# A change to a kernel

A Trainium2 kernel in raw Bass. Each change is traced through the code before it is run; then its result is given, and at the end why.

## The inputs

From the reference program:

~~~python
D_MODEL = 1024
BATCH = 1
SEQ = 512
DEPTH = 2
DEC_BATCH = 1
DEC_SEQ = 32
PAST_LEN = 256
CHUNK = 64
Q_BLOCK = 128
N_HEADS = 8
HEAD_DIM = 64
V_DIM = 2 * HEAD_DIM
ATTN_QK = N_HEADS * HEAD_DIM
ATTN_V = N_HEADS * V_DIM
D_LRU = D_MODEL
LRU_BLOCKS = 16
LRU_BW = D_LRU // LRU_BLOCKS
CONV_W = 4
LRU_C = 8.0
D_FF = 4 * D_MODEL
EPS = 1e-6
NEG = -1e30
IN_SIZES = (ATTN_QK, ATTN_QK, ATTN_QK, ATTN_QK, ATTN_V, D_LRU, D_LRU, D_MODEL, D_MODEL)
D_IN = 4 * ATTN_QK + ATTN_V + 2 * D_LRU + 2 * D_MODEL
kernel_name = "hybrid_diffattn_rglru_streaming_step"
_drawn_inputs = setup_inputs
def setup_inputs(seed: int = 0) -> dict:
    key = jax.random.key(seed)
    ks = jax.random.split(key, 32)
    f32 = jnp.float32
    nrm = lambda k, s, sc: jax.random.normal(k, s, f32) * sc
    gain = lambda k, s: 1.0 + 0.05 * jax.random.normal(k, s, f32)
    u = jax.random.uniform(ks[20], (DEPTH, D_LRU), f32, 0.9, 0.999)
    a_base = u ** (1.0 / LRU_C)
    lru_lambda = jnp.log(a_base) - jnp.log1p(-a_base)
    return {
        'x_prompt': nrm(ks[0], (BATCH, SEQ, D_MODEL), 1.0),
        'x_sample': nrm(ks[1], (DEC_BATCH, DEC_SEQ, D_MODEL), 1.0),
        'cache_k': nrm(ks[2], (DEPTH, DEC_BATCH, PAST_LEN, 2 * N_HEADS, HEAD_DIM), 1.0),
        'cache_v': nrm(ks[3], (DEPTH, DEC_BATCH, PAST_LEN, N_HEADS, V_DIM), 1.0),
        'state_conv': nrm(ks[4], (DEPTH, DEC_BATCH, CONV_W - 1, D_LRU), 1.0),
        'state_lru': nrm(ks[5], (DEPTH, DEC_BATCH, D_LRU), 0.5),
        'w_in': nrm(ks[6], (DEPTH, D_MODEL, D_IN), D_MODEL ** -0.5),
        'lambda_q1': nrm(ks[7], (DEPTH, HEAD_DIM), 0.1),
        'lambda_k1': nrm(ks[8], (DEPTH, HEAD_DIM), 0.1),
        'lambda_q2': nrm(ks[9], (DEPTH, HEAD_DIM), 0.1),
        'lambda_k2': nrm(ks[10], (DEPTH, HEAD_DIM), 0.1),
        'g_sub': gain(ks[11], (DEPTH, V_DIM)),
        'conv_w': nrm(ks[12], (DEPTH, CONV_W, D_LRU), CONV_W ** -0.5),
        'conv_b': nrm(ks[13], (DEPTH, D_LRU), 0.01),
        'w_rg': nrm(ks[14], (DEPTH, LRU_BLOCKS, LRU_BW, LRU_BW), LRU_BW ** -0.5),
        'b_rg': nrm(ks[15], (DEPTH, D_LRU), 0.01),
        'w_ig': nrm(ks[16], (DEPTH, LRU_BLOCKS, LRU_BW, LRU_BW), LRU_BW ** -0.5),
        'b_ig': nrm(ks[17], (DEPTH, D_LRU), 0.01),
        'lru_lambda': lru_lambda,
        'w_branch_attn': nrm(ks[18], (DEPTH, ATTN_V, D_MODEL), ATTN_V ** -0.5),
        'w_branch_lru': nrm(ks[19], (DEPTH, D_LRU, D_MODEL), D_LRU ** -0.5),
        'w_out': nrm(ks[21], (DEPTH, D_MODEL, D_MODEL), D_MODEL ** -0.5),
        'w_up': nrm(ks[22], (DEPTH, D_MODEL, D_FF), D_MODEL ** -0.5),
        'w_down': nrm(ks[23], (DEPTH, D_FF, D_MODEL), D_FF ** -0.5),
        'g_mix_pre': gain(ks[24], (DEPTH, D_MODEL)),
        'g_mix_post': gain(ks[25], (DEPTH, D_MODEL)),
        'g_mlp_pre': gain(ks[26], (DEPTH, D_MODEL)),
        'g_mlp_post': gain(ks[27], (DEPTH, D_MODEL)),
    }
def setup_inputs(seed=0):
    import zlib
    import numpy as np
    out = dict(_drawn_inputs(seed))
    spreads = {}
    factors = {'lambda_q2': 3.328, 'b_rg': 29.665, 'b_ig': 8.0}
    for name, (base, spread) in spreads.items():
        noise = np.random.default_rng([zlib.crc32(name.encode()), seed]).standard_normal(out[name].shape)
        drawn = base * np.exp(spread * noise) if base else spread * noise
        out[name] = __import__('jax').numpy.asarray(drawn.astype(out[name].dtype))
    for name, factor in factors.items():
        out[name] = (out[name] * factor).astype(out[name].dtype)
    return out
~~~

## The kernel

This version passes the check below. Parts that the changes do not touch are left out, as marked.

~~~python
import math
from contextlib import ExitStack
import concourse.bass as bass
from concourse import mybir
P = 128
ALU = mybir.AluOpType
ACT = mybir.ActivationFunctionType
F32 = mybir.dt.float32
F32R = mybir.dt.float32r
EPS = 1e-6
NHEAD = 8
HD = 64
# ... lines 13 to 15 left out
KT = 8
NS = 32
NP_ = 512
NT = NS + NP_
# ... lines 20 to 26 left out
WR = 4
TL = 144
T_GB, T_WA, T_WL, T_WO, T_MLP = 48, 56, 64, 72, 80
(R_GPRE, R_GPOST, R_MPRE, R_MPOST, R_CW, R_CB, R_BR, R_BI, R_LAM, R_SC, R_SL) = (0, 1, 2, 3, 4, 8, 9, 10, 11, 12, 15)
NEG_DIST = 2.6e32
HW = (288, 256)
HC = (slice(0, 288), slice(288, 544))
CHUNKS = ((0,), (1,), (2, 3), (4, 5), (6, 7))
def need(eng, sem, value, first=False):
    if first or isinstance(value, int) and value <= 0:
        return
    eng.wait_ge(sem, value)
# ... lines 39 to 45 left out
def hybrid_encoder(nc, A, out):
    DEPTH = A["w_in"].shape[0]
    with ExitStack() as ctx:
        base = (nc.sbuf_base + 31) // 32 * 32
        arena = {}
        def at(name, shape, dt, offset):
            size = 4
            for s in shape[1:]:
                size *= s
            assert offset + size <= nc.sbuf_usable_end, (name, offset + size)
            arena[name] = (offset, size)
            return nc.alloc_sbuf_tensor_at(name, shape, dt, offset=offset)
# ... lines 58 to 63 left out
        def sb(name, shape, dt=F32):
            size = 4
            for s in shape[1:]:
                size *= s
            return at(name, shape, dt, room(size))
        def sem(name):
            return ctx.enter_context(nc.semaphore(name))
        TILE = NT * 4
        X = sb("X", [P, KT, NT])
# ... lines 73 to 78 left out
        ident = sb("ident", [P, P])
        ones = sb("ones", [P, P])
        dist_p = sb("dist_p", [P, NP_])
        dist_s = sb("dist_s", [NS, NKS])
# ... lines 83 to 88 stand in the diff
        warm = sb("warm", [P, 1])
        rs_tok = sb("rs_tok", [P, 5])
        mx = sb("mx", [P, 2, 2])
        neg_mx = sb("neg_mx", [P, 2, 2])
        lsum = sb("lsum", [P, 2, 2])
        rl = sb("rl", [P, 2, 2])
# ... lines 95 to 99 left out
        H_AT = room(2 * KT * TILE)
        h_hi = at("h_hi", [P, KT, NT], F32R, H_AT)
        h_lo = at("h_lo", [P, KT, NT], F32R, H_AT + KT * TILE)
        l_hi = at("l_hi", [P, KT, NT], F32R, H_AT)
        m_hi = at("m_hi", [P, KT, NT], F32R, H_AT + KT * TILE)
        BIG = room(4 * KT * TILE)
# ... lines 106 to 139 left out
        acc_y = at("acc_y", [P, NT], F32, R_AT + TILE)
        sq = at("sq", [P, 2, NT], F32, R_AT + 2 * TILE)
        rn = at("rn", [P, NT], F32, R_AT + 4 * TILE)
        r2q = at("r2q", [P, NT], F32, R_AT + 5 * TILE)
        x_in = at("x_in", [P, 5, KT * P], F32, BIG)
        rows = at("rows", [32, KT * P], F32, BIG + 5 * 4096)
# ... lines 146 to 158 stand in the diff
            sem, ("x_turned", "par_turned", "par_step", "lam_step", "lam_act"))
        h_hi_ready, h_lo_ready, x_squared, x_summed, x_ssq, x_rs = map(
            sem, ("h_hi_ready", "h_lo_ready", "x_squared", "x_summed", "x_ssq", "x_rs"))
        y_squared, y_summed, y_ssq, y_rs, y_scaled, x_new = map(
            sem, ("y_squared", "y_summed", "y_ssq", "y_rs", "y_scaled", "x_new"))
        half_done, half_evacuated, first_halves_out, xsq_ready = map(
            sem, ("half_done", "half_evacuated", "first_halves_out", "xsq_ready"))
        rs_turned, rs_tok_ready = sem("rs_turned"), sem("rs_tok_ready")
        qk_hi_ready, qk_lo_ready, k_turned, k_staged = map(sem, ("qk_hi_ready", "qk_lo_ready", "k_turned", "k_staged"))
        v_bank_done, v_hi_ready, v_lo_ready = sem("v_bank_done"), sem("v_hi_ready"), sem("v_lo_ready")
        stored = [sem("stored0"), sem("stored1")]
        v_stored = sem("v_stored")
        past_landed, past_turned, pk_hi_ready, pk_lo_ready, pv_hi_ready, pv_lo_ready = map(
            sem, ("past_landed", "past_turned", "pk_hi_ready", "pk_lo_ready", "pv_hi_ready", "pv_lo_ready"))
        bias_ready, scores_done, biased, max_ready, exp_done, norm_step, p_ready = map(
            sem, ("bias_ready", "scores_done", "biased", "max_ready", "exp_done", "norm_step", "p_ready"))
        p_turned, pt_hi_ready, pt_lo_ready, pv_done, o_placed = map(
            sem, ("p_turned", "pt_hi_ready", "pt_lo_ready", "pv_done", "o_placed"))
        o_squared, o_ssq, o_rs, o_normed, o_hi_ready, o_lo_ready = map(
            sem, ("o_squared", "o_ssq", "o_rs", "o_normed", "o_hi_ready", "o_lo_ready"))
        wg_zero, wg_landed, hist_ready, conv_first, conv_step, gates_done, lru_act, lru_step = map(
            sem, ("wg_zero", "wg_landed", "hist_ready", "conv_first", "conv_step", "gates_done", "lru_act", "lru_step"))
        gelu_done, ga_done, gb_done, l_hi_ready, l_lo_ready, b_scaled, m_hi_ready, m_lo_ready = map(
            sem, ("gelu_done", "ga_done", "gb_done", "l_hi_ready", "l_lo_ready", "b_scaled", "m_hi_ready", "m_lo_ready"))
        relu2_done, u_hi_ready, u_lo_ready, f_scaled = map(sem, ("relu2_done", "u_hi_ready", "u_lo_ready", "f_scaled"))
        f_gained, half_trio = sem("f_gained"), sem("half_trio")
        out_turned, last_turned, last_placed, out_stored = map(sem, ("out_turned", "last_turned", "last_placed", "out_stored"))
        out_placed, out_placed_dve = sem("out_placed"), sem("out_placed_dve")
        last_stored = sem("last_stored")
        def own_wait(eng):
# ... lines 189 to 197 left out
        def pair_tile(l, p, i):
            n = TL * l + 12 * p + i
            if p == 0 and i < 4:
                return TileNo(n, i, (0, 1, 2, 4)[i], 0)
            hi = 2 if i == 5 else (i + p + (i > 5)) % 2
            return TileNo(n, i % WR, hi, n - (2 if i in (5, 6, 7) else 1))
        def out_tile(l, i):
            return TileNo(TL * l + T_WO + i, i % WR, deep=i > 5)
        def mlp_tile(l, c, later, j):
            return TileNo(TL * l + (T_MLP + 32 * c) + later + j, j, deep=True)
# ... lines 208 to 216 stand in the diff
            return 17 * l + 9 * s
        def halves(t):
            return t.rearrange("p (a b) -> p a b", a=2)
        def cols(g):
            return slice(0, P) if g == 0 else slice(NS + P * (g - 1), NS + P * g)
        def rr(p):
            return rr_end[:] if p == 3 else L[:, 2 * p + 2, :]
        def v_rows_at(p):
            return GA[:, 2 * p:2 * p + 2, :].rearrange("p a b -> p (a b)")[:, 0:4 * 256].rearrange("p (g c) -> p g c", g=4)
        def v_sample_at(p):
# ... lines 227 to 234 stand in the diff
            return columns("w_in", l, 4 * j + p if j < 4 else 16 + 8 * ((j - 4) // 2) + 2 * p + j % 2)
        o_turns = [(0,), (1, 2), (3,), (), (4,), (5, 6), (), (7,)]
# ... lines 237 to 247 stand in the diff
            def load_layer(l):
                def pair(p, first=0):
                    for j in range(first, 12):
                        load(TileNo(TL * l + 12 * p + j, j % WR), pair_source(l, p, j))
                pair(0, WR)
                with sp.Fori(1, 4) as p:
                    pair(p)
                for first, name, block in ((T_GB, "w_in", 48), (T_WA, "w_branch_attn", 0), (T_WL, "w_branch_lru", 0), (T_WO, "w_out", 0)):
                    with sp.Fori(0, KT // WR) as r:
                        for j in range(WR):
                            load(TileNo(TL * l + first + WR * r + j, j), columns(name, l, block + WR * r + j))
                for c in range(2):
                    with sp.Fori(0, 4) as r:
                        for j in range(WR):
                            load(mlp_tile(l, c, 4 * r, j), columns("w_up", l, 16 * c + 4 * r + j))
# ... lines 263 to 270 stand in the diff
                    for i in range(WR):
                        load(pair_tile(l + 1, 0, i), pair_source(l + 1, 0, i))
            for g in range(5):
                sp.wait_ge(out_placed, 2 * g + 2 if g < 3 else g + 4)
                need(sp, out_placed_dve, g - 2)
                to = out["y_sample"][0] if g == 0 else out["y_prompt"][0, P * (g - 1):P * g, :]
                sp.dma_start(to, y_out[0:NS if g == 0 else P, g, :, :].rearrange("p a b -> p (a b)")).then_inc(out_stored, 16)
            sp.wait_ge(out_stored, 16 * 5)
        @block.gpsimd
        def _(pool):
            pool.memset(ident[:], 0.0).then_inc(const_step, 1)
            pool.wait_ge(const_step, 1)
            pool.affine_select(out=ident[:], in_=ident[:], compare_op=ALU.not_equal, fill=1.0, base=0,
                               pattern=[[-1, P]], channel_multiplier=1).then_inc(ident_ready, 1)
            pool.iota(dist_p[:], [[-1, NP_]], base=NP_ - P, channel_multiplier=1,
# ... lines 286 to 291 stand in the diff
                    pool.dma_start(lq[:, l, j, :], A[name][l].partition_broadcast(P)).then_inc(lam_landed, 16)
                with nc.allow_non_contiguous_dma(reason="128 values"):
                    pool.dma_start(gs[:, l:l + 1], A["g_sub"][l].rearrange("(p o) -> p o", o=1)).then_inc(lam_landed, 16)
            def load_gate_weights(l, p):
# ... lines 296 to 299 left out
                for u in range(2):
                    for j, name in enumerate(("w_rg", "w_ig")):
                        for b in range(2):
                            pool.dma_start(w_gate[64 * b:64 * b + 64, u, j, 64 * b:64 * b + 64],
                                           A[name][l, 4 * p + 2 * u + b]).then_inc(wg_landed, 16)
            def load_past(l, p):
                g = 4 * l + p
                need(pool, past_turned, g, first=p == 0)
# ... lines 308 to 315 stand in the diff
                        :, :, P * p:P * p + P]).then_inc(past_landed, 16)
                pool.dma_start(pv_raw[:], A["cache_v"][l, 0].rearrange("(a t) h d -> t a (h d)", t=P)[
                    :, :, 256 * p:256 * p + 256]).then_inc(past_landed, 16)
            def past_lo(g):
                pool.wait_ge(pv_hi_ready, g + 1)
                pool.tensor_tensor(pv_lo[:], pv_raw[:], pv_hi[:].bitcast(F32), ALU.subtract).then_inc(pv_lo_ready, 1)
            def store_k(l, p, m):
# ... lines 323 to 328 left out
                pool.dma_start(out["sample_k"][l, 0].rearrange("t h d -> t (h d)")[:, c:c + P], stage[0:NS, m, 0, :]).then_inc(stored[m], 16)
# ... lines 330 to 378 left out
        def _(pe):
# ... lines 380 to 409 left out
            def x_sums(l, h, ks):
                for k in ks:
                    pe.wait_ge(xsq_ready, 10 * l + 5 * h + (1, 2, 3, 3, 4, 4, 5, 5)[k])
                    mm = half_sum(h, Y[:, k, HC[h]], k == 0, k == KT - 1)
                if ks[-1] == KT - 1:
                    mm.then_inc(x_ssq, 1)
# ... lines 416 to 421 stand in the diff
                for h in range(2):
                    for k in range(KT):
                        if h == 0 and k == 0:
                            tile_in(n)
# ... lines 426 to 437 left out
                        elif k == 0 and h == 0:
                            tile_in(n1)
                        mm = half_gemm(n1, H, 0, trio_bank(1, h), h, (k,))
                        if k == KT - 1:
# ... lines 442 to 452 stand in the diff
                            x_sums(l, 0, (2 * k, 2 * k + 1))
                        if h == 1 and S % 2 == 0 and k >= 5:
                            x_sums(l, 1, (2 * k - 10, 2 * k - 9))
# ... lines 456 to 592 left out
            def down_end(l):
# ... lines 594 to 601 left out
                tile_in(n1)
                half_gemm(n1, U_, 8, trio_bank(1, 0), 0, range(KT), first=False).then_inc(half_done, 1)
                half_gemm(n, U_, 0, trio_bank(1, 1), 1, range(0, 6), end=False)
                y_half_sum(l, 1, 0)
# ... lines 606 to 629 stand in the diff
                    g = 4 * l + p
                    n, n1, n2, n3 = (pair_tile(l, p, i) for i in range(4))
                    if p == 0:
                        trio(2 * l, (n, n1, n2))
# ... lines 634 to 726 left out
            pe.transpose(PX[:, 3, 0:P], last[:].rearrange("p l r k -> p (l r k)"), ident[:]).then_inc(last_turned, 1)
            for grp in range(5):
                for half in range(2):
                    pe.wait_ge(x_new, x_count(2 * DEPTH) + 5 * (grp > 2) + 3 + 2 * half)
# ... lines 731 to 740 left out
        def _(act):
            def split_hi(n, first=False):
                act.wait_ge(w_landed[n.slot], 4 * (n.value - n.slot) + 16)
                need(act, tile_done, n.held, first=first)
                act.activation(w_hi[:, n.hi, :, :], w_raw[:, n.slot, :, :], ACT.Copy).then_inc(w_hi_ready, 1)
# ... lines 746 to 755 stand in the diff
            def half_log(dst, ssq, value, done, h):
                act.wait_ge(ssq, value)
                act.activation(dst[:, HC[h]], PX[:, h, 0:HW[h]], ACT.Ln, scale=1.0 / (KT * P), bias=eps_col[:, 0:1]).then_inc(done, 1)
            def half_exp(dst, done, count, h):
                act.wait_ge(done, count)
                act.activation(dst[:, HC[h]], dst[:, HC[h]], ACT.Exp, scale=-0.5).then_inc(done, 1)
# ... lines 762 to 768 left out
            def x_square(l, k):
                if k == 0:
                    need(act, x_ssq, 3 * l, first=l == 0)
                    act.activation(acc_x[:], X[:, k, :], ACT.Square).then_inc(x_squared, 1)
                else:
                    if k > 2:
                        act.wait_ge(x_summed, 7 * l + k - 2)
                    act.activation(sq[:, k % 2, :], X[:, k, :], ACT.Square).then_inc(x_squared, 1)
            def mix_out(l, i, h=None):
# ... lines 778 to 787 left out
                if h is None:
                    act.activation(halves(to), proj(n), ACT.Square, scale=0.5).then_inc(y_squared, 1)
                    act.activation(halves(Y[:, i, :]), proj(n), ACT.Copy, scale=gain(l, i, R_GPOST)).then_inc(evacuated, 1)
                else:
                    o = trio_bank(n.slot % 2, h)
                    act.activation(to[:, HC[h]], o, ACT.Square, scale=0.5).then_inc(y_squared, 1)
                    act.activation(Y[:, i, HC[h]], o, ACT.Copy, scale=gain(l, i, R_GPOST)).then_inc(half_evacuated if h == 0 else evacuated, 1)
            def f_square(l, m, h=None):
# ... lines 796 to 804 left out
                act.activation(Y[:, m, c], Y[:, m, c], ACT.Copy, scale=gain(l, m, R_MPOST)).then_inc(f_gained, 1)
# ... lines 806 to 833 left out
            def qk_split(l, p, i):
                g = 4 * l + p
                act.wait_ge(evacuated, TL * l + 12 * p + i + 1)
                act.activation(qk_hi[:, i, :], T[:, i % 2, :], ACT.Copy).then_inc(qk_hi_ready, 1)
# ... lines 838 to 856 left out
            def exponents(l, p, s):
# ... lines 858 to 860 left out
                for m in range(2):
                    buf = s1[0:nr, s % 3, 0:w] if m == 0 else s2[0:nr, b, 0:w]
                    act.activation(buf, buf, ACT.Exp, bias=neg_mx[0:nr, b, m:m + 1], scale=SCALE,
                                   accum_out=lsum[0:nr, b, m:m + 1]).then_inc(exp_done, 1)
            def p_split(l, p, s):
# ... lines 866 to 869 left out
                act.activation(pt_hi[:, 0:nk, 0:w], PX[:, 2, 0:P * nk].rearrange("p (k c) -> p k c", c=P)[:, :, 0:w], ACT.Copy).then_inc(pt_hi_ready, 1)
            def place_o(l, p, s):
# ... lines 872 to 874 left out
                act.activation(O[:, 2 * p + u, c], PX[:, 3, 0:w], ACT.Copy).then_inc(o_placed, 1)
# ... lines 876 to 879 left out
            def gate_a(l, p, u):
                act.wait_ge(evacuated, TL * l + 12 * p + 10 + u + 1)
                act.activation(GA[:, 2 * p + u, :], T[:, u, :], ACT.Tanh, scale=0.5).then_inc(ga_done, 1)
            def conv_start(l, p, u):
# ... lines 884 to 887 left out
                act.activation(uc[:], U[:, u, 0:LW], ACT.Identity, scale=gain(l, f, R_CW), bias=gain(l, f, R_CB)).then_inc(conv_first, 1)
            def gate_acts(l, p, u):
# ... lines 890 to 894 left out
                for j, t in enumerate((tr, ti)):
                    act.activation(t[:].rearrange("p (a b) -> p a b", a=2), PX[:, 2 * j:2 * j + 2, 0:LH], ACT.Tanh, scale=0.5,
                                   bias=gain(l, f, R_BR + j)).then_inc(lru_act, 1)
                act.wait_ge(lru_act, 5 * g2 + 1)
                act.activation(aa[:], tr[:], ACT.Exp, scale=gain(l, f, R_LAM), bias=gain(l, f, R_LAM)).then_inc(lru_act, 1)
                act.wait_ge(lru_act, 5 * g2 + 3)
                act.activation(tr[:], tr[:], ACT.Tanh, scale=gain(l, f, R_LAM), bias=gain(l, f, R_LAM)).then_inc(lru_act, 1)
            def lru_root(l, p, u):
                g2 = 2 * (4 * l + p) + u
                act.wait_ge(lru_step, 12 * g2 + 2)
                act.activation(tm[:], tm[:], ACT.Sqrt, scale=-1.0).then_inc(lru_act, 1)
# ... lines 906 to 911 left out
            def sub_log(l, p, u):
# ... lines 913 to 915 left out
                act.activation(halves(rr(p)), PX[:, 2:4, 0:HT], ACT.Ln, scale=1.0 / VD, bias=eps_col[:, 0:1]).then_inc(o_rs, 1)
            def sub_exp(l, p, u):
                g2 = 2 * (4 * l + p) + u
                act.wait_ge(o_rs, 2 * g2 + 1)
                act.activation(rr(p), rr(p), ACT.Exp, scale=-0.5).then_inc(o_rs, 1)
            def up_four(l, c, r):
                first = isinstance(r, int) and c == 0
                for j in range(4):
# ... lines 924 to 931 left out
                    act.activation(u_hi[:, i, :], T[:, j % 2, :], ACT.Copy).then_inc(u_hi_ready, 1)
# ... lines 933 to 941 left out
            def down_end(l):
                split_hi(mlp_tile(l, 1, 28, 1))
                split_hi(mlp_tile(l, 1, 28, 2))
                split_hi(mlp_tile(l, 1, 28, 3))
                load_table(ACT.Ln)
                if l < DEPTH - 1:
                    split_hi(pair_tile(l + 1, 0, 0))
                f_square(l, 6)
# ... lines 950 to 978 stand in the diff
                N = TileNo(TL * l, 0)
                for p in range(4):
                    for i in range(5):
                        if p > 0 or i > 2:
                            split_hi(pair_tile(l, p, i + 1 if i < 4 else 6))
# ... lines 984 to 1034 left out
                for i in range(8):
# ... lines 1036 to 1048 left out
                    act.activation(GB[:, i, :], T[:, i % 2, :], ACT.Tanh, scale=0.5).then_inc(gb_done, 1)
# ... lines 1050 to 1058 left out
                    for f in o_turns[i]:
                        act.wait_ge(o_normed, 8 * l + f + 1)
                        act.activation(o_hi[:, f, :], O[:, f, :], ACT.Copy).then_inc(o_hi_ready, 1)
                with act.Fori(0, KT // 4) as r:
                    for j in range(4):
# ... lines 1064 to 1069 left out
                        act.activation(l_hi[:, i, :], L[:, i, :], ACT.Copy).then_inc(l_hi_ready, 1)
                with act.Fori(0, KT // 4) as r:
                    for j in range(4):
# ... lines 1073 to 1076 left out
                        act.activation(m_hi[:, i, :], GB[:, i, :], ACT.Copy).then_inc(m_hi_ready, 1)
# ... lines 1078 to 1090 left out
                for c in range(2):
# ... lines 1092 to 1094 left out
                    if c == 0:
                        act.wait_ge(x_ssq, 3 * l + 3)
                        act.activation(halves(r2q[:]), PX[:, 0:2, 0:HT], ACT.Ln, scale=1.0 / (KT * P), bias=eps_col[:, 0:1]).then_inc(x_rs, 1)
                        act.wait_ge(x_rs, 6 * l + 5)
                        act.activation(r2q[:], r2q[:], ACT.Exp, scale=-1.0).then_inc(x_rs, 1)
# ... lines 1100 to 1113 left out
            act.activation(last_t[:], PX[:, 3, 0:P], ACT.Copy).then_inc(last_placed, 1)
            for grp in range(5):
                nr = NS if grp == 0 else P
                for half in range(2 if grp < 3 else 1):
                    act.wait_ge(out_turned, 2 * grp + half + 1)
                    act.activation(y_out[0:nr, grp, half, :], out_bank(grp, half)[0:nr, :], ACT.Copy).then_inc(out_placed, 1)
        @block.vector
        def _(dve):
            def split_lo(n):
# ... lines 1123 to 1132 stand in the diff
                    dve.wait_ge(x_squared, 8 * l + k + 1)
                    if k > 1:
                        dve.wait_ge(x_summed, 7 * l + k - 1)
                    dve.tensor_tensor(acc_x[:], acc_x[:], sq[:, k % 2, :], ALU.add).then_inc(x_summed, 1)
            def y_sum(l, s, t, c=slice(0, NT)):
# ... lines 1138 to 1140 left out
                dve.tensor_tensor(acc_y[:, c], acc_y[:, c], sq[:, t % 2, c], ALU.add).then_inc(y_summed, 1)
            def x_chunk(l, s, h, c):
# ... lines 1143 to 1152 left out
                dve.tensor_tensor(X[:, kk, HC[h]], X[:, kk, HC[h]], Y[:, kk, HC[h]], ALU.add).then_inc(x_new, 1)
# ... lines 1154 to 1183 left out
            def first_two_out(S):
# ... lines 1185 to 1198 left out
                for j in range(2):
                    dve.wait_ge(tile_done, n.value + j + 1)
                    if S % 2:
                        dve.tensor_scalar(T[:, j, HC[1]], trio_bank(j, 1), 0.0, None, ALU.max).then_inc(evacuated, 1)
                    else:
                        dve.tensor_tensor(T[:, j, HC[1]], trio_bank(j, 1), rs[:, HC[1]], ALU.mult).then_inc(evacuated, 1)
            def f_last(l, h):
# ... lines 1206 to 1217 left out
                dve.tensor_tensor(Y[:, 7, HC[h]], Y[:, 7, HC[h]], r2q[:, HC[h]], ALU.mult).then_inc(f_scaled, 1)
# ... lines 1219 to 1280 left out
            def bias_max(l, p, s):
# ... lines 1282 to 1296 left out
                for m in range(2):
                    dve.tensor_tensor_reduce(out=s1[0:nr, s % 3, 0:w] if m == 0 else s2[0:nr, b, 0:w], in0=PX[0:nr, m, 0:w], in1=bias,
                                             scale=1.0, scalar=-3.0e38, op0=ALU.add, op1=ALU.max,
                                             accum_out=mx[0:nr, b, m:m + 1]).then_inc(biased, 1)
# ... lines 1301 to 1331 left out
            def lru_a(l, p, u):
# ... lines 1333 to 1339 left out
                dve.scalar_tensor_tensor(out=ti[:], in0=ti[:], scalar=1.0, in1=uc[:], op0=ALU.add, op1=ALU.mult).then_inc(lru_step, 1)
            def lru_b(l, p, u):
# ... lines 1342 to 1346 left out
                dve.tensor_tensor_scan(tm[:, 0:NS], aa[:, 0:NS], ti[:, 0:NS], gain(l, f, R_SL), ALU.mult, ALU.add).then_inc(lru_step, 1)
                dve.tensor_tensor_scan(tm[:, PR:PR + NP_], aa[:, PR:PR + NP_], ti[:, PR:PR + NP_], 0.0, ALU.mult, ALU.add).then_inc(lru_step, 1)
                dve.wait_ge(gelu_done, g2 + 1)
                dve.wait_ge(lru_step, 12 * g2 + 6)
                dve.tensor_tensor(L[:, f, 0:NS], L[:, f, 0:NS], tm[:, 0:NS], ALU.mult).then_inc(lru_step, 1)
                dve.tensor_tensor(L[:, f, NS:NT], L[:, f, NS:NT], tm[:, PR:PR + NP_], ALU.mult).then_inc(lru_step, 1)
                dve.tensor_copy(last[:, l, 0:3, f], U[:, u, 547:550]).then_inc(lru_step, 1)
                dve.tensor_copy(last[:, l, 3:6, f], U[:, u, NS:NS + 3]).then_inc(lru_step, 1)
                dve.tensor_copy(last[:, l, 6:7, f], tm[:, PR + NP_ - 1:PR + NP_]).then_inc(lru_step, 1)
                dve.tensor_copy(last[:, l, 7:8, f], tm[:, NS - 1:NS]).then_inc(lru_step, 1)
            def sub_norm(l, p, u):
# ... lines 1358 to 1360 left out
                dve.scalar_tensor_tensor(out=O[:, f, :], in0=O[:, f, :], scalar=gs[:, l:l + 1], in1=rr(p), op0=ALU.mult, op1=ALU.mult).then_inc(o_normed, 1)
            def up_four(l, c, r):
                first = isinstance(r, int) and c == 0
                for j in range(4):
# ... lines 1365 to 1367 left out
                    if not (first and j < 2):
                        dve.wait_ge(u_lo_ready, 16 * (2 * l + c) + 4 * r + j - 1)
                        dve.wait_ge(tile_done, n.value + 1)
                        if first:
                            dve.tensor_scalar(T[:, j % 2, HC[0]], trio_bank(2 if j == 2 else 1, 0), 0.0, None, ALU.max)
                            dve.tensor_scalar(T[:, j % 2, HC[1]], trio_bank(2 if j == 2 else 1, 1), 0.0, None, ALU.max).then_inc(evacuated, 1)
# ... lines 1374 to 1378 left out
            def f_tile(l, m):
                n = mlp_tile(l, 1, 16 + 2 * m - 2 * (m % 2), 2 * (m % 2))
                dve.wait_ge(tile_done, n.value + 2)
                for half in range(2):
                    cl = slice(HT * half, HT * half + HT)
                    dve.tensor_tensor(Y[:, m, cl], Y[:, m, cl], PJ[:, m % 2, half, 0:HT], ALU.add).then_inc(evacuated, 1)
# ... lines 1385 to 1388 left out
            def down_four(l, c, r):
                for j in range(2):
# ... lines 1391 to 1393 left out
                    if c == 0:
                        dve.wait_ge(tile_done, n.value + 2)
                        for half in range(2):
# ... lines 1397 to 1399 left out
                            dve.tensor_copy(Y[:, m, cl], PJ[:, j, half, 0:HT]).then_inc(evacuated, 1)
# ... lines 1401 to 1419 left out
            dve.wait_ge(const_step, 3)
            lam_init = [0.8 - 0.6 * math.exp(-0.3 * l) for l in range(DEPTH)]
            dve.tensor_scalar(bias_p[:], dist_p[:], -1.0, None, ALU.mult).then_inc(lam_step, 1)
            dve.tensor_scalar(bias_s[:], dist_s[:], -1.0, None, ALU.mult).then_inc(lam_step, 1)
            dve.wait_ge(lam_step, 2)
            dve.tensor_tensor(dist_p[:], dist_p[:], bias_p[:], ALU.max).then_inc(lam_step, 1)
# ... lines 1426 to 1446 stand in the diff
            zl = [par[:, :, 16 * l + R_LAM] for l in range(DEPTH)]
            step = [0]
            def link(ins):
# ... lines 1450 to 1452 left out
            for l in range(DEPTH):
                i = dve.tensor_scalar(lsc[:, 2, KT * l:KT * l + KT], zl[l], -1.0, None, ALU.mult)
            link(i)
            for l in range(DEPTH):
# ... lines 1457 to 1462 stand in the diff
            link(dve.tensor_tensor(lsc[:, 3, :], lsc[:, 3, :], lsc[:, 1, :], ALU.mult))
            link(dve.tensor_tensor(lsc[:, 4, :], lsc[:, 3, :], lsc[:, 3, :], ALU.mult))
            terms = 9
            link(dve.tensor_scalar(lsc[:, 5, :], lsc[:, 4, :], 1.0 / (2 * terms - 1), None, ALU.mult))
# ... lines 1467 to 1469 left out
            link(dve.scalar_tensor_tensor(out=lsc[:, 5, :], in0=lsc[:, 5, :], scalar=1.0, in1=lsc[:, 3, :], op0=ALU.add, op1=ALU.mult))
            link(dve.scalar_tensor_tensor(out=lsc[:, 5, :], in0=lsc[:, 5, :], scalar=2.0, in1=lsc[:, 2, :], op0=ALU.mult, op1=ALU.add))
            for l in range(DEPTH):
                link(dve.tensor_scalar(zl[l], lsc[:, 5, KT * l:KT * l + KT], -4.0, None, ALU.mult))
            dve.wait_ge(lam_act, 2)
# ... lines 1475 to 1488 stand in the diff
                for p in range(4):
                    for i in range(5):
                        if p > 0 or i == 4:
                            split_lo(pair_tile(l, p, i + 1 if i < 4 else 6))
# ... lines 1493 to 1504 left out
                        if i == 3 and p == 0:
                            dve.wait_ge(rs_turned, l + 1)
                            dve.tensor_copy(rs_tok[:], PX[:, 0, 0:10].rearrange("p (g c) -> p g c", c=2)[:, :, 0]).then_inc(rs_tok_ready, 1)
# ... lines 1508 to 1652 left out
~~~

## The check

Each version is built for the chip and then run in the instruction-level simulator with its race detector on. The run must end, and the outputs must be finite and agree with the reference within bounds. A version can fail by a data race, a semaphore race, a deadlock, NaN or inf, wrong values, a read of memory that it has not written, or a refusal by the build. The simulator fills memory that was never written with NaN and refuses most reads of bytes that still belong to an earlier tile.

## Change 1, to the kernel above

~~~diff
--- before.py
+++ after.py
@@ -83,6 +83,7 @@
         bias_p = sb("bias_p", [P, NP_])
         bias_s = sb("bias_s", [NS, NKS])
         par = sb("par", [P, KT, 32])
+        first_gain = sb("first_gain", [P, KT])
         gs = sb("gs", [P, 2])
         neg_lam = sb("neg_lam", [P, 2])
         eps_col = sb("eps_col", [P, 1])
@@ -146,13 +147,16 @@
         lq = at("lq", [P, 2, 4, HD], F32, BIG + 6 * 4096)
         lprod = at("lprod", [P, HD], F32, BIG + 7 * 4096)
         lsc = at("lsc", [P, 8, KT * 2], F32, BIG + 7 * 4096 + 256)
+        gain_row = at("gain_row", [KT, P], F32, BIG + 7 * 4096 + 1024)
         y_out = at("y_out", [P, 5, 2, 512], F32, BIG)
         last_t = at("last_t", [P, P], F32, BIG + 5 * 4096)
         PJ = ctx.enter_context(nc.psum_tensor("PJ", [P, 2, 2, 512], F32))
         PX = ctx.enter_context(nc.psum_tensor("PX", [P, 4, 512], F32))
         w_landed = [sem(f"w_landed{i}") for i in range(WR)]
         w_hi_ready, w_lo_ready, tile_done, evacuated = map(sem, ("w_hi_ready", "w_lo_ready", "tile_done", "evacuated"))
-        x_landed, par_landed, lam_landed = map(sem, ("x_landed", "par_landed", "lam_landed"))
+        x_landed = [sem(f"x_landed{g}") for g in range(5)]
+        par_landed, lam_landed, gain_landed, gain_turned, gain_ready = map(sem, ("par_landed", "lam_landed", "gain_landed", "gain_turned", "gain_ready"))
+        small_landed, x_in_act, x_in_dve = map(sem, ("small_landed", "x_in_act", "x_in_dve"))
         const_step, ident_ready = sem("const_step"), sem("ident_ready")
         lambda_chain, param_chain = sem("lambda_chain"), sem("param_chain")
         x_turned, par_turned, par_step, lam_step, lam_act = map(
@@ -208,9 +212,9 @@
         def trio_bank(j, h):
             return PJ[:, j, h, 0:HW[h]] if j < 2 else PX[:, 2 + h, 0:HW[h]]
         def x_count(S):
-            return 0 if S == 0 else KT + 10 * (S - 1)
+            return 10 * (S - 1)
         def x_whole(S):
-            return KT + 10 * S
+            return 10 * S
         def squares(l, s):
             return 19 * l + 10 * s
         def sums(l, s):
@@ -227,8 +231,18 @@
             return L[0:NS, 2 * p + 1, 0:256]
         def proj(n):
             return PJ[:, n.slot % 2, :, 0:HT]
+        def pre_gain(S, k):
+            return first_gain[:, k:k + 1] if S == 0 else gain(S // 2, k, R_MPRE if S % 2 else R_GPRE)
+        def x_bank(g, b):
+            return PX[:, b, :] if g == 4 else PX[:, 2 + b, :] if g == 3 else PJ[:, g - 1, b, :]
         def gain(l, k, row):
             return par[:, k, 16 * l + row:16 * l + row + 1]
+        SMALL = [(row, name) for row, name in (
+            (R_GPRE, "g_mix_pre"), (R_GPOST, "g_mix_post"), (R_MPRE, "g_mlp_pre"), (R_MPOST, "g_mlp_post"),
+            (R_CB, "conv_b"), (R_BR, "b_rg"), (R_BI, "b_ig"), (R_LAM, "lru_lambda"), (R_SL, "state_lru"))]
+        def load_small(eng, row, name, landed):
+            eng.dma_start(rows[row:row + 16 * (DEPTH - 1) + 1:16, :],
+                          A[name].rearrange("l o d -> (l o) d") if name == "state_lru" else A[name]).then_inc(landed, 16)
         def columns(name, l, block):
             return A[name].rearrange("l (k p) (b n) -> l b p k n", p=P, n=P)[l, block]
         def pair_source(l, p, j):
@@ -237,11 +251,13 @@
         def down_source(l, c, half, m):
             return A["w_down"].rearrange("l (c h k p) (m n) -> l c h m p k n", c=2, h=2, p=P, n=P)[l, c, half, m]
         block = ctx.enter_context(nc.Block())
-        PAR_DMAS = 9 + 2 * DEPTH
         @block.sync
         def _(sp):
-            sp.dma_start(x_in[0:NS, 0, :], A["x_sample"][0]).then_inc(x_landed, 16)
-            sp.dma_start(x_in[:, 1:5, :], A["x_prompt"][0].rearrange("(g t) d -> t g d", t=P)).then_inc(x_landed, 16)
+            def load_x(g):
+                if g == 0:
+                    sp.dma_start(x_in[0:NS, 0, :], A["x_sample"][0]).then_inc(x_landed[0], 16)
+                else:
+                    sp.dma_start(x_in[:, g, :], A["x_prompt"][0, P * (g - 1):P * g, :]).then_inc(x_landed[g], 16)
             def load(n, source):
                 sp.wait_ge(tile_done, n.value - WR + 1)
                 sp.dma_start(w_raw[:, n.slot, :, :], source).then_inc(w_landed[n.slot], 16)
@@ -263,8 +279,13 @@
                     with sp.Fori(0, 4) as r:
                         for j in range(WR):
                             load(mlp_tile(l, c, 16 + 4 * r, j), down_source(l, c, j % 2, 2 * r + j // 2))
+            for g in range(3):
+                load_x(g)
             for i in range(WR):
                 sp.dma_start(w_raw[:, i, :, :], pair_source(0, 0, i)).then_inc(w_landed[i], 16)
+                if i == 1:
+                    load_x(3)
+                    load_x(4)
             for l in range(DEPTH):
                 load_layer(l)
                 if l < DEPTH - 1:
@@ -286,6 +307,11 @@
                       allow_small_or_imprecise_dtypes=True).then_inc(const_step, 1)
             pool.iota(dist_s[:], [[-1, NKS]], base=PAST, channel_multiplier=1,
                       allow_small_or_imprecise_dtypes=True).then_inc(const_step, 1)
+            for row, name in SMALL[4:]:
+                load_small(pool, row, name, small_landed)
+            for l in range(DEPTH):
+                pool.dma_start(rows[16 * l + R_CW:16 * l + R_CW + 4, :], A["conv_w"][l]).then_inc(small_landed, 16)
+                pool.dma_start(rows[16 * l + R_SC:16 * l + R_SC + 3, :], A["state_conv"][l, 0]).then_inc(small_landed, 16)
             pool.memset(w_gate[:], 0.0).then_inc(wg_zero, 1)
             for l in range(DEPTH):
                 for j, name in enumerate(("lambda_q1", "lambda_k1", "lambda_q2", "lambda_k2")):
@@ -308,8 +334,10 @@
                 need(pool, pv_lo_ready, g, first=p == 0)
                 if p > 0:
                     need(pool, lru_step, 24 * (g - 1), first=p == 1)
+                elif l > 0:
+                    pool.wait_ge(x_new, x_whole(2 * l))
                 else:
-                    pool.wait_ge(x_new, x_whole(2 * l))
+                    pool.wait_ge(x_in_dve, 5)
                 own_wait(pool)
                 for m in range(2):
                     pool.dma_start(pk_raw[:, :, m, :], A["cache_k"][l, 0].rearrange("(a t) (m h) d -> m t a (h d)", t=P, m=2)[m][
@@ -416,6 +444,23 @@
             def y_half_sum(l, s, h):
                 pe.wait_ge(y_summed, sums(l, s) + ((7, 9) if s == 0 else (7, 8))[h])
                 half_sum(h, acc_y[:, HC[h]]).then_inc(y_ssq, 1)
+            def turn_x(g):
+                pe.wait_ge(x_landed[g], 16)
+                if g == 4:
+                    pe.wait_ge(x_in_dve, 1)
+                    pe.wait_ge(gain_ready, 1)
+                for b in range(2):
+                    for k in range(4):
+                        mm = pe.transpose(x_bank(g, b)[:, P * k:P * k + P], x_in[:, g, P * (4 * b + k):P * (4 * b + k) + P], ident[:])
+                    mm.then_inc(x_turned, 1)
+            def turn_par():
+                pe.wait_ge(par_landed, 16 * 4)
+                pe.wait_ge(small_landed, 16 * (5 + 2 * DEPTH))
+                pe.wait_ge(x_in_act, 4)
+                pe.wait_ge(x_in_dve, 5)
+                for k in range(KT):
+                    mm = pe.transpose(PX[:, 1, 32 * k:32 * k + 32], rows[0:32, P * k:P * k + P], ident[0:32, 0:32])
+                mm.then_inc(par_turned, 1)
             def trio(S, tiles):
                 l = S // 2
                 n, n1, n2 = tiles
@@ -442,11 +487,20 @@
                             mm.then_inc(tile_done if h == 1 else half_trio, 1)
                         if h == 0 and k == 4:
                             tile_in(n2)
+                            if S == 0:
+                                pe.wait_ge(x_in_act, 3)
+                                pe.wait_ge(x_in_dve, 4)
                         later = range(2 * k - 8, 2 * k - 6) if h == 0 else (k,)
                         if h == 1 or k >= 4:
                             mm = half_gemm(n2, H, 0, trio_bank(2, h), h, later)
                         if h == 1 and k == KT - 1:
                             mm.then_inc(tile_done, 1)
+                        if S == 0 and h == 0 and k in (0, 2):
+                            turn_x(3 + k // 2)
+                        if S == 0 and h == 0 and k == KT - 1:
+                            turn_par()
+                        if S == 0 and h == 1 and k == 5:
+                            pe.wait_ge(par_step, 1)
                         if h == 0 and k == 1 and S > 0:
                             y_half_sum((S - 1) // 2, (S - 1) % 2, 1)
                         if h == 1 and S % 2 == 0 and k < 4:
@@ -606,24 +660,14 @@
                 half_gemm(n, U_, 0, trio_bank(1, 1), 1, range(6, 8), end=False).then_inc(tile_done, 1)
                 half_gemm(n1, U_, 8, trio_bank(1, 1), 1, range(KT), first=False).then_inc(tile_done, 1)
             pe.wait_ge(ident_ready, 1)
-            pe.wait_ge(par_landed, 16 * PAR_DMAS)
+            pe.wait_ge(x_landed[0], 16)
             for k in range(KT):
-                mm = pe.transpose(PX[:, 0, 32 * k:32 * k + 32], rows[0:32, P * k:P * k + P], ident[0:32, 0:32])
-            mm.then_inc(par_turned, 1)
-            pe.wait_ge(x_landed, 32)
-            for k in range(KT):
-                need(pe, x_new, k - 1)
-                for grp in range(5):
-                    if grp == 0:
-                        o = PJ[:, k % 2, 0, 0:NS]
-                    else:
-                        o = PJ[:, k % 2, (grp - 1) // 2, (NS if grp < 3 else 0) + P * ((grp - 1) % 2):][:, 0:P]
-                    if grp == 0:
-                        mm = pe.transpose(o, x_in[0:NS, 0, P * k:P * k + P], ident[0:NS, 0:NS])
-                    else:
-                        mm = pe.transpose(o, x_in[:, grp, P * k:P * k + P], ident[:])
-                mm.then_inc(x_turned, 1)
-            pe.wait_ge(x_new, KT)
+                mm = pe.transpose(PX[:, 0, NS * k:NS * k + NS], x_in[0:NS, 0, P * k:P * k + P], ident[0:NS, 0:NS])
+            mm.then_inc(x_turned, 1)
+            turn_x(1)
+            pe.wait_ge(gain_landed, 16)
+            pe.transpose(PX[:, 1, 0:KT], gain_row[:], ident[0:KT, 0:KT]).then_inc(gain_turned, 1)
+            turn_x(2)
             for l in range(DEPTH):
                 N = TileNo(TL * l, 0)
                 for p in range(4):
@@ -746,10 +790,14 @@
             def load_table(func):
                 act.activation(warm[:], eps_col[:], func)
             def h_chunk(S, h, c):
-                l = S // 2
-                act.wait_ge(x_new, CHUNKS[c][-1] + 1 if S == 0 else x_count(S) + 5 * h + c + 1)
+                if S == 0:
+                    act.wait_ge(x_in_act, 2 * h + 2)
+                    act.wait_ge(x_in_dve, 2 * h + 3)
+                    act.wait_ge(gain_ready, 1)
+                else:
+                    act.wait_ge(x_new, x_count(S) + 5 * h + c + 1)
                 for k in CHUNKS[c]:
-                    act.activation(h_hi[:, k, HC[h]], X[:, k, HC[h]], ACT.Copy, scale=gain(l, k, R_MPRE if S % 2 else R_GPRE)).then_inc(h_hi_ready, 1)
+                    act.activation(h_hi[:, k, HC[h]], X[:, k, HC[h]], ACT.Copy, scale=pre_gain(S, k)).then_inc(h_hi_ready, 1)
             def x_chunk_square(h, c):
                 kk = slice(CHUNKS[c][0], CHUNKS[c][-1] + 1)
                 act.activation(Y[:, kk, HC[h]], X[:, kk, HC[h]], ACT.Square).then_inc(xsq_ready, 1)
@@ -950,29 +998,43 @@
                 if l < DEPTH - 1:
                     split_hi(pair_tile(l + 1, 0, 1))
                 f_square(l, 7, 0)
-            for row, name in ((R_GPRE, "g_mix_pre"), (R_GPOST, "g_mix_post"), (R_MPRE, "g_mlp_pre"), (R_MPOST, "g_mlp_post"),
-                              (R_CB, "conv_b"), (R_BR, "b_rg"), (R_BI, "b_ig"), (R_LAM, "lru_lambda"), (R_SL, "state_lru")):
-                act.dma_start(rows[row:row + 16 * (DEPTH - 1) + 1:16, :], A[name].rearrange("l o d -> (l o) d") if name == "state_lru" else A[name]).then_inc(par_landed, 16)
-            for l in range(DEPTH):
-                act.dma_start(rows[16 * l + R_CW:16 * l + R_CW + 4, :], A["conv_w"][l]).then_inc(par_landed, 16)
-                act.dma_start(rows[16 * l + R_SC:16 * l + R_SC + 3, :], A["state_conv"][l, 0]).then_inc(par_landed, 16)
+            def place_x(g):
+                act.wait_ge(x_turned, 2 * g)
+                act.activation(X[:, 0:4, cols(g)], x_bank(g, 0).rearrange("p (k c) -> p k c", k=4), ACT.Copy).then_inc(x_in_act, 1)
+            act.dma_start(gain_row[:], A["g_mix_pre"][0].rearrange("(k p) -> k p", p=P)).then_inc(gain_landed, 16)
+            for row, name in SMALL[:4]:
+                load_small(act, row, name, par_landed)
+            act.wait_ge(const_step, 1)
+            load_table(ACT.Exp)
+            place_x(1)
+            place_x(2)
+            split_hi(pair_tile(0, 0, 0))
+            h_chunk(0, 0, 0)
+            h_chunk(0, 0, 1)
+            split_hi(pair_tile(0, 0, 1))
+            h_chunk(0, 0, 2)
+            place_x(3)
+            h_chunk(0, 0, 3)
+            h_chunk(0, 0, 4)
+            split_hi(pair_tile(0, 0, 2))
+            place_x(4)
+            x_chunk_square(0, 0)
+            x_chunk_square(0, 1)
+            h_chunk(0, 1, 0)
+            h_chunk(0, 1, 1)
+            h_chunk(0, 1, 2)
+            x_chunk_square(0, 2)
+            h_chunk(0, 1, 3)
+            x_chunk_square(0, 3)
+            h_chunk(0, 1, 4)
+            x_chunk_square(0, 4)
             act.wait_ge(par_step, 2)
             act.activation(lsc[:, 1, :], lsc[:, 0, :], ACT.Exp, scale=-1.0).then_inc(lam_act, 1)
+            split_hi(pair_tile(0, 0, 3))
+            for c in range(5):
+                x_chunk_square(1, c)
             act.wait_ge(lam_step, 4)
             act.activation(lsc[:, 7, 0:4], lsc[:, 6, 0:4], ACT.Exp).then_inc(lam_act, 1)
-            for k in range(KT):
-                act.wait_ge(x_turned, k + 1)
-                c = NS + 2 * P
-                act.activation(X[:, k, 0:c], PJ[:, k % 2, 0, 0:c], ACT.Copy)
-                act.activation(X[:, k, c:NT], PJ[:, k % 2, 1, 0:2 * P], ACT.Copy).then_inc(x_new, 1)
-            act.wait_ge(par_step, 1)
-            load_table(ACT.Ln)
-            for i in range(WR):
-                split_hi(pair_tile(0, 0, i))
-            for h in range(2):
-                for c in range(5):
-                    h_chunk(0, h, c)
-                    x_chunk_square(h, c)
             x_rs_half(0, 0)
             x_rs_half(0, 1)
             for l in range(DEPTH):
@@ -1123,10 +1185,9 @@
                 dve.wait_ge(w_hi_ready, n.value + 1)
                 dve.tensor_tensor(w_lo[:, n.slot, :, :], w_raw[:, n.slot, :, :], w_hi[:, n.hi, :, :].bitcast(F32), ALU.subtract).then_inc(w_lo_ready, 1)
             def h_rest(S, h, c):
-                l = S // 2
                 for k in CHUNKS[c]:
                     dve.wait_ge(h_hi_ready, 16 * S + 8 * h + k + 1)
-                    dve.scalar_tensor_tensor(out=h_lo[:, k, HC[h]], in0=X[:, k, HC[h]], scalar=gain(l, k, R_MPRE if S % 2 else R_GPRE),
+                    dve.scalar_tensor_tensor(out=h_lo[:, k, HC[h]], in0=X[:, k, HC[h]], scalar=pre_gain(S, k),
                                              in1=h_hi[:, k, HC[h]].bitcast(F32), op0=ALU.mult, op1=ALU.subtract).then_inc(h_lo_ready, 1)
             def x_sum(l, k):
                 if k > 0:
@@ -1426,21 +1487,36 @@
             dve.wait_ge(lam_step, 3)
             dve.tensor_tensor(dist_s[:], dist_s[:], bias_s[:], ALU.max)
             dve.memset(dist_p[0:CHUNK, NP_ - CHUNK:NP_], NEG_DIST)
-            dve.wait_ge(lam_landed, 16 * 5 * DEPTH)
-            for l in range(DEPTH):
-                for j in range(2):
-                    i = dve.tensor_tensor_reduce(out=lprod[:], in0=lq[:, l, 2 * j, :], in1=lq[:, l, 2 * j + 1, :], scale=1.0, scalar=0.0,
-                                                 op0=ALU.mult, op1=ALU.add, accum_out=lsc[:, 6, 2 * l + j:2 * l + j + 1])
-                    if l == DEPTH - 1 and j == 1:
-                        i.then_inc(lam_step, 1)
-                    else:
-                        i.then_inc(lambda_chain, 1)
-                        dve.wait_ge(lambda_chain, 2 * l + j + 1)
-            for l in range(DEPTH):
-                dve.tensor_scalar(gs[:, l:l + 1], gs[:, l:l + 1], 1.0 - lam_init[l], None, ALU.mult)
+            def place_x(g):
+                if g == 0:
+                    dve.wait_ge(x_turned, 1)
+                    dve.tensor_copy(X[:, :, 0:NS], PX[:, 0, 0:256].rearrange("p (k c) -> p k c", k=KT)).then_inc(x_in_dve, 1)
+                    return
+                dve.wait_ge(x_turned, 2 * g + 1)
+                dve.tensor_copy(X[:, 4:8, cols(g)], x_bank(g, 1).rearrange("p (k c) -> p k c", k=4)).then_inc(x_in_dve, 1)
+            place_x(0)
+            place_x(1)
+            dve.wait_ge(gain_turned, 1)
+            dve.tensor_copy(first_gain[:], PX[:, 1, 0:KT]).then_inc(gain_ready, 1)
+            place_x(2)
+            split_lo(pair_tile(0, 0, 0))
+            h_rest(0, 0, 0)
+            h_rest(0, 0, 1)
+            split_lo(pair_tile(0, 0, 1))
+            h_rest(0, 0, 2)
+            place_x(3)
+            h_rest(0, 0, 3)
+            h_rest(0, 0, 4)
+            place_x(4)
+            split_lo(pair_tile(0, 0, 2))
+            h_rest(0, 1, 0)
+            h_rest(0, 1, 1)
+            h_rest(0, 1, 2)
+            h_rest(0, 1, 3)
             dve.wait_ge(par_turned, 1)
-            dve.tensor_copy(par[:], PX[:, 0, 0:256].rearrange("p (k r) -> p k r", r=32)).then_inc(par_step, 1)
+            dve.tensor_copy(par[:], PX[:, 1, 0:256].rearrange("p (k r) -> p k r", r=32)).then_inc(par_step, 1)
             dve.wait_ge(par_step, 1)
+            h_rest(0, 1, 4)
             for l in range(DEPTH):
                 dve.tensor_scalar(par[:, :, 16 * l + R_BR:16 * l + R_BR + 2], par[:, :, 16 * l + R_BR:16 * l + R_BR + 2], 0.5, None, ALU.mult)
                 dve.tensor_scalar(par[:, :, 16 * l + R_GPOST], par[:, :, 16 * l + R_GPOST], 0.5, None, ALU.mult)
@@ -1457,6 +1533,19 @@
                 i = dve.tensor_tensor(lsc[:, 0, KT * l:KT * l + KT], lsc[:, 2, KT * l:KT * l + KT], zl[l], ALU.max)
             link(i)
             dve.tensor_scalar(lsc[:, 2, :], lsc[:, 2, :], 0.0, None, ALU.max).then_inc(par_step, 1)
+            split_lo(pair_tile(0, 0, 3))
+            dve.wait_ge(lam_landed, 16 * 5 * DEPTH)
+            for l in range(DEPTH):
+                for j in range(2):
+                    i = dve.tensor_tensor_reduce(out=lprod[:], in0=lq[:, l, 2 * j, :], in1=lq[:, l, 2 * j + 1, :], scale=1.0, scalar=0.0,
+                                                 op0=ALU.mult, op1=ALU.add, accum_out=lsc[:, 6, 2 * l + j:2 * l + j + 1])
+                    if l == DEPTH - 1 and j == 1:
+                        i.then_inc(lam_step, 1)
+                    else:
+                        i.then_inc(lambda_chain, 1)
+                        dve.wait_ge(lambda_chain, 2 * l + j + 1)
+            for l in range(DEPTH):
+                dve.tensor_scalar(gs[:, l:l + 1], gs[:, l:l + 1], 1.0 - lam_init[l], None, ALU.mult)
             dve.wait_ge(lam_act, 1)
             link(dve.tensor_scalar(lsc[:, 3, :], lsc[:, 1, :], 2.0, None, ALU.add))
             link(dve.reciprocal(lsc[:, 3, :], lsc[:, 3, :]))
@@ -1475,14 +1564,6 @@
             for l in range(DEPTH):
                 link(dve.tensor_tensor(neg_lam[:, l:l + 1], lsc[:, 7, 2 * l + 1:2 * l + 2], lsc[:, 7, 2 * l:2 * l + 1], ALU.subtract))
                 link(dve.tensor_scalar(neg_lam[:, l:l + 1], neg_lam[:, l:l + 1], -lam_init[l], None, ALU.add))
-            split_lo(pair_tile(0, 0, 0))
-            split_lo(pair_tile(0, 0, 1))
-            for c in range(5):
-                h_rest(0, 0, c)
-            split_lo(pair_tile(0, 0, 2))
-            for c in range(5):
-                h_rest(0, 1, c)
-            split_lo(pair_tile(0, 0, 3))
             first_two_out(0)
             for l in range(DEPTH):
                 N = TileNo(TL * l, 0)
~~~

### Trace

1. Hunks in order.
 - SBUF: `first_gain` [128,8] is added (32 bytes per partition). `gain_row` is placed at BIG+7*4096+1024.
 - Semaphores: `x_landed` becomes five. `gain_*`, `small_landed`, `x_in_act` and `x_in_dve` are new.
 - `x_count` and `x_whole` drop the initial KT.
 - Helpers `pre_gain`, `x_bank`, `SMALL` and `load_small` are added.
 - SP loads x per group. Pool takes nine small DMAs. `load_past` at l=0 waits `x_in_dve` 5.
 - PE: `turn_x` and `turn_par` are moved into `trio(0)`.
 - ACT: `place_x`, early `load_table(ACT.Exp)`, and a new order of splits, chunks and squares.
 - DVE: `place_x`, the gain copy, and the parameter and lambda chains moved later.

2. `gain_row` bytes. `lsc` spans +256 to +768 (8*16*4 = 512). `gain_row` spans +1024 to +1536. x_in ends at 5*4096 and `rows` at 6*4096, and `lq` takes 2048 bytes after that. Nothing printed overlaps.

3. DMA counts. `par_landed` gets four DMAs and the wait is 64. `small_landed` gets 5+2*2 = 9 and the wait is `16 * (5 + 2 * DEPTH)` = 144. `gain_landed` is 16 and each `x_landed[g]` is 16. Every wait is for the full total, so the DMA rule in the Trainium skill (DMA: Bandwidth & Descriptors), that only the full count means landed, is met.

4. `x_turned` values. Group 0 gives 1. Group g then gives 2g after b=0 and 2g+1 after b=1. ACT waits `2 * g` and DVE waits `2 * g + 1`. For g=1: 2 and 3; for g=4: 8 and 9. One engine increments, in order, and the values agree.

5. Do PSUM banks get reused too soon?
 - Group 0 uses PX0, gain PX1, groups 1 and 2 PJ, group 3 PX2/PX3, group 4 PX0/PX1.
 - Group 4 waits `x_in_dve` 1 and `gain_ready` 1, the readers of PX0 and PX1.
 - Trio writes PJ only after `h_hi_ready`, and `h_chunk` has waited `x_in_act` 2 and `x_in_dve` 3, so both PJ places are read.
 - Trio writes PX2 from k=4, after `x_in_act` 3 and `x_in_dve` 4. PX3 follows in h=1.
 - `turn_par` writes PX1 after `x_in_act` 4 and `x_in_dve` 5.
 - `x_sums(l, 1, ...)` reuses PX1 at h=1, k=5, and the new `pe.wait_ge(par_step, 1)` stands before it.

 All closed by those waits.

6. Is there a cycle between PE, ACT and DVE?
 - k=0 needs tiles 0 and 1 and chunk 0, and both engines issue those without needing group 3.
 - PE then issues `turn_x(3)`. After k=2, which needs chunk 2, it issues `turn_x(4)`.
 - k=4 needs chunk 3, which on both engines follows `place_x(3)` (x_turned 6 and 7, already issued). Tile 2 on DVE follows `place_x(4)` (9), also issued.
 - `turn_par` needs places 4, which wait on nothing later.
 - DVE waits `par_turned` before `h_rest(0, 1, 4)`, and PE gave it at h=0, k=7.
 - At h=1, `x_sums` for k=0..3 needs squares 2, 3, 4 and 5. ACT issues those by the end of the h=1 chunks.
 - k=5 needs square 6. That follows `par_step` 2 and `split_hi` of tile 3. DVE reaches `par_step` 2 before `split_lo` of tile 3.

 No cycle appears.

7. Lambda chain. `lam_step` counts bias_p 1, bias_s 2, dist_p 3, and the last reduction 4. ACT gives `lam_act` 1 before waiting for 4, and DVE waits `lam_act` 1 only after the reduction. No circle.

8. X and gain visibility. DVE writes X[:, 4:8] and `first_gain`, then reads both in `h_rest`. Each `h_rest` waits `h_hi_ready`, which ACT gives after `x_in_dve` 3 (or 5) and `gain_ready` 1. The completion therefore comes back to DVE through ACT. That also covers ACT's own X writes, through `x_in_act`. Closed.

9. `load_past` at l=0. The old wait on `x_new` 8 also implied that `rows` and `lq` had been read. `x_in_dve` 5 does not: `turn_par` itself starts after it. Whether `pk_raw` or `pv_raw` shares bytes with those is in left-out lines, so this stays open as a possible risk only.

10. `x_new` constants. S≥1 gives 10 each, so the last output wait is 10*3+5+3+2 = 40 = `x_whole(4)`. Consistent.

11. The moved table load: `act.wait_ge(const_step, 1)` then `load_table(ACT.Exp)`, which runs `act.activation(warm[:], eps_col[:], func)`. Who writes `eps_col` before that?
 - Before the change the first load stood after `act.wait_ge(par_step, 1)`, a DVE increment late in DVE's start-up.
 - Now the only wait ahead of it is `const_step` 1.
 - Pool's opening lines are printed in full: `pool.memset(ident[:], 0.0).then_inc(const_step, 1)` comes first, with nothing before it. The two iotas make 2 and 3, and `dve.wait_ge(const_step, 3)` needs exactly these three.
 - A DVE increment on the same semaphore would let that wait, and Pool's own wait for 1, be met by the wrong producer. So value 1 stands for the ident memset alone.
 - ACT's start-up is printed too. It issues DMAs and then this load, with no write of `eps_col`.

 Hence no printed line orders a write of `eps_col` ahead of this read. The writer itself is in left-out lines. If it is in DVE's left-out start-up or Pool's later part, neither has any path to ACT at this point. The Trainium skill (Architecture — The Big Picture) says the engines run in parallel and synchronize only through semaphores, so DVE being early in time would not order it.

12. Later uses of `eps_col` in `x_rs_half` come after `par_step` 2 and `lam_step` 4, so they are ordered behind DVE. Only the warm-up read lost its order. Its result is not used, so values would not show it, but the race detector would.

13. Weighing. Bank reuse, counts and cycles close. The early `eps_col` read comes first in the run and has no ordering in the printed lines. The `load_past` overlap is second and uncertain. The forecast is a data race between ACT's warm-up read and the `eps_col` write.

Verdict before the run: it fails with a data race (chance of passing: 36 in 100).

### Result

The version failed with a data race.

~~~text
RaceCondition: Single-core race (core 0)
READ(eps_col_63) without proper synchronization with prior op WRITE(eps_col_63) which is DVE instruction #2, but this READ is only synchronized with DVE instructions through #0.
Prior Instruction I-18915 : DVE Memset out=[dt.float32@eps_col_63_set:[[1, 128], [1, 1]]] mode=Const constant=897988541 
Current Instruction I-15809 : ACT Activation wait:S[const_step]>=1 out=[dt.float32@warm_64_set:[[1, 128], [1, 1]]] in=[dt.float32@eps_col_63_set:[[1, 128], [1, 1]], 0, 1, 0] func=ActivationFunctionType.Exp 
~~~

## Trying a fix

Step 11 found this fault. The message's READ is `load_table(ACT.Exp)` behind `const_step` 1, and its WRITE is the memset of `eps_col`, DVE instruction #2. That wait orders no DVE instruction. The repair needs a DVE increment issued after the memset; `lam_step` is the earliest printed.

~~~diff
--- before.py
+++ after.py
@@ -1005,5 +1005,5 @@
             for row, name in SMALL[:4]:
                 load_small(act, row, name, par_landed)
-            act.wait_ge(const_step, 1)
+            act.wait_ge(lam_step, 2)
             load_table(ACT.Exp)
             place_x(1)
~~~

The printed DVE code from `bias_p` onward writes no `eps_col`, so instruction #2 precedes both increments counted by `lam_step` 2. The third increment follows DVE's own wait for 2, so the count is safe. Those increments need only Pool's `const_step` 3, which waits on nothing from ACT, so no cycle arises. The remaining risk is a hidden fault: the weaker wait in `load_past` may no longer cover reads of `rows` or `lq`. A pass is somewhat likelier than not. Chance of passing: 66 in 100.

The patched version passed the check.

The run confirms that the race on `eps_col` is gone and that no second fault shows in the check; the patched version was not run on a chip. The patch cures the fault. Its value 2 also waits for `bias_s`, one DVE instruction more than the order needs. The memset itself stands in left-out lines, so its place before `bias_p` rests on the message's number #2 and on the pass. The change stays whole, but the load and ACT's work behind it now wait for DVE, and so for Pool's `const_step` 3. No other printed place needs mending.

## Why change 1 failed

The deciding rule is the one that step 11 names: engines run in parallel and synchronize only through semaphores. The Trainium skill (PSUM — Partial Sum Buffer) calls VectorE's queue strict FIFO, so an increment of a DVE compute instruction (not of a nop) after the memset gives a real order.

In the passing kernel `load_table(ACT.Ln)` stood after ACT's waits for `par_step` 2, `lam_step` 4 and `par_step` 1, all raised later in DVE's program.

On a chip the read could take old bytes, but in the printed lines `warm` is written only by `load_table` and never read. The later printed reads of `eps_col` follow DVE waits. So likely only the checker objects; not run.

The trace in hindsight. Step 11 decided it and holds: it left the writer of `eps_col` open between DVE's left-out start-up and Pool's later part, and the message confirms the first. Step 12's claim that only the warm-up read lost its order also stands.

Step 1 is inexact on PE: only `turn_x(3)`, `turn_x(4)` and `turn_par` run in `trio(0)`, while groups 0, 1 and 2 are turned before it. Step 6 names only square 6 for k=5, but `x_sums(l, 1, (0, 1))` waits for square 7 as well; ACT issues it in the same loop, so the conclusion holds.

Step 9 left open whether `pk_raw` or `pv_raw` overlaps `rows` or `lq`. The patched version keeps `pool.wait_ge(x_in_dve, 5)` and passed, so the check finds no fault there; a chip is not run.

To carry over. When an instruction such as a table warm-up is moved earlier, list every operand it reads, a dummy input included, and check that a wait still ahead of it counts an increment ordered after the write of that operand, whether the writing engine raises it or another engine that has itself waited for the write.
